# A change to a kernel

A Trainium2 kernel in raw Bass. Each change is traced through the code before it is run; then its result is given, and at the end why.

## The inputs

From the reference program:

~~~python
D_MODEL = 1024
BATCH = 1
SEQ = 256
DEPTH = 2
GRID_W = 64
CTX_LEN = 256
HEAD_DIM = 64
ATTN_SCALE = HEAD_DIM ** -0.5
BLOCK = 128
N_MIX_HEADS = D_MODEL // HEAD_DIM
A_HEADS = N_MIX_HEADS // 2
A_KV_HEADS = A_HEADS // 4
A_WINDOW = 128
B_HEADS = N_MIX_HEADS - A_HEADS
NA_KH_MAX = 8
NA_KW = 16
NA_QCOLS = 16
NA_KCOLS = 32
C_HEADS = D_MODEL // (2 * HEAD_DIM)
C_VDIM = 2 * HEAD_DIM
ROPE_THETA = 10000.0
ROPE_AXIS_DIM = HEAD_DIM // 2
FF_DIM = 256 * math.ceil(8 * D_MODEL / (3 * 256))
N_EXPERTS = 8
TOP_K = 2
EXPERT_FF = 7 * D_MODEL // 2
LN_EPS = 1e-5
N_EVEN = (DEPTH + 1) // 2
N_ODD = DEPTH // 2
DN_ALPHA = (2 * DEPTH) ** 0.25
DN_BETA = (8 * DEPTH) ** -0.25
MASK_VALUE = -1e30
A_Q = A_HEADS * HEAD_DIM
A_KV = A_KV_HEADS * HEAD_DIM
B_W = B_HEADS * HEAD_DIM
AB_SPLITS = [A_Q, A_Q + A_KV, A_Q + 2 * A_KV, A_Q + 2 * A_KV + B_W, A_Q + 2 * A_KV + 2 * B_W]
AB_IN = A_Q + 2 * A_KV + 3 * B_W
AB_OUT = A_Q + B_W
C_QK = C_HEADS * 2 * HEAD_DIM
~~~

The reference program's inputs, by name, type and shape:

~~~text
x: float32 [1, 256, 1024]
c: float32 [1, 1024]
ctx: float32 [1, 256, 1024]
c_ctx: float32 [1024]
w_mod: float32 [2, 1024, 6144]
b_mod: float32 [2, 6144]
ln_g: float32 [2, 2, 1024]
ln_b: float32 [2, 2, 1024]
w_in_ab: float32 [1, 1024, 2304]
w_out_ab: float32 [1, 1024, 1024]
sink_a: float32 [1, 8]
rpb_b: float32 [1, 8, 15, 31]
w_in_c: float32 [1, 1024, 3072]
w_out_c: float32 [1, 1024, 1024]
lam_c: float32 [1, 4, 64]
subln_c: float32 [1, 128]
w_ffn_up: float32 [1, 1024, 5632]
w_ffn_down: float32 [1, 2816, 1024]
w_router: float32 [1, 1024, 8]
w_exp_up: float32 [1, 8, 1024, 7168]
w_exp_down: float32 [1, 8, 3584, 1024]
~~~

## The kernel

This version passes the check below. Parts that the changes do not touch are left out, as marked.

~~~python
import math
from contextlib import ExitStack
import numpy as np
import concourse.bass as bass
from concourse import mybir
F32 = mybir.dt.float32
F32R = mybir.dt.float32r
U32 = mybir.dt.uint32
I32 = mybir.dt.int32
ALU = mybir.AluOpType
ACT = mybir.ActivationFunctionType
AX = mybir.AxisListType
P = 128
D = 1024
KT = D // P
SEQ = 256
CTX = 256
BLK = 4
TOK = BLK * P
DEPTH = 2
HD = 64
GRID_W = 64
ROWS = SEQ // GRID_W
# ... lines 24 to 34 left out
EFF = 3584
EFT = EFF // P
# ... lines 37 to 41 left out
CW = 2048
# ... lines 43 to 46 left out
LANE = 32
RING = 4
MRING = 8
DR = 2 * ROWS - 1
DC = 2 * NKW - 1
ZL = 2 * GRID_W - 1
C_ID, C_ROT, C_MA, C_MB, C_COS, C_SIN, C_IOTA = 0, 128, 256, 768, 832, 1088, 1344
C_ALL = 1352
NS = 3
BIG = 2 * P
SMALLS = NS * LANE
PARTS = SEQ // LANE
NC = NE * PARTS
# ... lines 60 to 96 left out
def item_constants():
# ... lines 98 to 102 left out
    cm[:, M_SUM:M_SUM + LANE] = np.tile(np.eye(LANE, dtype=np.float32), (P // LANE, 1))
# ... lines 104 to 121 left out
def trunk(nc, x, ctx_in, vecs, consts, item_consts, w_mod, ln_g, ln_b, w_in_ab, w_out_ab, sink_a, rpb, w_in_c,
          w_out_c, lam_c, subln, w_up, w_down, w_router, w_eup, w_edown, out):
    ctx = ExitStack()
    with ctx:
        base = 16512
        def sb(name, shape, dt, off):
            return nc.alloc_sbuf_tensor_at(name, shape, dt, offset=base + off)
        def sem(name):
            return ctx.enter_context(nc.semaphore(name))
        K = 1024
        X = sb("X", [P, BLK, D], F32, 0)
        HH = sb("HH", [P, KT, TOK], F32R, 16 * K)
        HL = sb("HL", [P, KT, TOK], F32R, 32 * K)
        ROWS_AT = sb("ROWS_AT", [P, KT, TOK], F32, 32 * K)
        RAW = sb("RAW", [P, RING, CW], F32, 48 * K)
        WH = sb("WH", [P, 2, CW], F32R, 80 * K)
        WL = sb("WL", [P, 2, CW], F32R, 96 * K)
        CN = sb("CN", [P, C_ALL], F32, 112 * K)
        o = 112 * K + 5440
        assert 4 * C_ALL <= 5440
        ZERO = sb("ZERO", [P, 512], F32, o); o += 2048
        VT = sb("VT", [P, 160], F32, o); o += 640
        ST = sb("ST", [P, KT, LANE], F32, o); o += 1024
# ... lines 145 to 150 left out
        R0 = 125 * K
        assert o <= R0, o
        F = sb("F", [P, KT, TOK], F32, R0)
        ROWS_PRE = sb("ROWS_PRE", [P, 2, 512], F32, R0 + 58 * K)
        RAWF = sb("RAWF", [P, 2, CW], F32, R0 + 16 * K)
        QT = sb("QT", [P, 8, TOK], F32, R0)
        KTT = sb("KTT", [P, 8, TOK], F32, R0 + 16 * K)
        V0 = sb("V0", [P, BLK, 640], F32, R0 + 32 * K)
        BIAS = sb("BIAS", [P, 2, B_HEADS, SEQ], F32, R0 + 42 * K)
        V1 = sb("V1", [P, BLK, D], F32, R0 + 32 * K)
        TQ = sb("TQ", [P, P], F32, R0 + 48 * K)
        S = sb("S", [P, 2, 4, 512], F32, R0 + 58 * K)
# ... lines 163 to 165 left out
        OSB = sb("OSB", [P, D], F32, R0 + 78 * K)
        OSBX = sb("OSBX", [P, D], F32, R0 + 52 * K)
# ... lines 168 to 170 left out
        GT = sb("GT", [P, FT, TOK], F32, R0)
        GH = sb("GH", [P, 2, 4, TOK], F32R, R0 + 44 * K)
        GL = sb("GL", [P, 2, 4, TOK], F32R, 16 * K)
        T = sb("T", [P, 2, 512], F32, R0 + 60 * K)
        SUMH = sb("SUMH", [P, 2, 4, CTX], F32R, R0 + 44 * K)
        SUML = sb("SUML", [P, 2, 4, CTX], F32R, R0 + 52 * K)
        DIFH = sb("DIFH", [P, 4, CTX], F32R, R0 + 64 * K)
        DIFL = sb("DIFL", [P, 4, CTX], F32R, R0 + 68 * K)
        COMB = sb("COMB", [P, 512], F32, R0 + 80 * K)
        COMC = ZERO
        GATE = sb("GATE", [P, 2, D], F32, R0 + 64 * K)
        LNR = sb("LNR", [P, 2, D], F32, R0 + 72 * K)
        TMP = sb("TMP", [P, 512], F32, R0 + 80 * K)
        WR = sb("WR", [P, KT, LANE], F32, 113 * K)
        LSUM = sb("LSUM", [P, SEQ], F32, R0 + 48 * K)
        NST = EFT // 4
# ... lines 187 to 189 left out
        WITH2 = 4
        GATHERS = (3, 4)
        order = [(who, "u", st, kq) for st in range(NST) for who, kq in up_order]
        order += [(who, "d", st, 0) for st in range(NST) for who in (0, 1, "big", 2)]
# ... lines 194 to 200 stand in the diff
        THREES = 5
        order1 = [(0, "u", st, kq) for st in range(LEAD) for kq in range(4)]
        st0, j0 = SINGLE
        order1 += [(j0, "u", st0, 0), (j0, "u", st0, 1), ("big", "u", 0, 0), (j0, "u", st0, 2), (j0, "u", st0, 3)]
        for p, ((st0, j0), (st1, j1)) in enumerate(PAIRS[:THREES]):
            for (st, j), kqs, big in (((st0, j0), (0, 1), 0), ((st0, j0), (2, 3), None), ((st1, j1), (0,), 1),
                                      ((st1, j1), (1, 2), 2), ((st1, j1), (3,), None)):
                order1 += [(j, "u", st, kq) for kq in kqs]
                if big is not None:
                    order1.append(("big", "u", *divmod(1 + 3 * p + big, 4)))
        for n, ((st0, j0), (st1, j1)) in enumerate(PAIRS[THREES:]):
            st = 4 + n
            order1 += [(j0, "u", st0, 0), ("big", "u", st, 0), (j0, "u", st0, 1), ("big", "u", st, 1),
                       (j0, "u", st0, 2), (j0, "u", st0, 3), ("big", "u", st, 2), (j1, "u", st1, 0), (j1, "u", st1, 1),
                       (j1, "u", st1, 2), ("big", "u", st, 3), (j1, "u", st1, 3)]
        assert 1 + 3 * THREES == 4 * 4 and len(PAIRS) - THREES == NST - 4
        assert sorted(map(str, order1)) == sorted(map(str, order[:len(order1)]))
        order1 += order[len(order1):]
        CPI = len(order)
        BPI = 6 * NST
# ... lines 221 to 226 stand in the diff
        FS = sb("FS", [P, KT, NS * LANE], F32, 0)
        SEL = sb("SEL", [P, 2, NS * P], F32, 3 * K)
        GA = sb("GA", [P, EFT, BIG], F32, 16 * K)
        HE = sb("HE", [P, KT, BIG], F32R, 44 * K)
        LE = sb("LE", [P, KT, BIG], F32R, 52 * K)
        TH = sb("TH", [P, 2, 4, BIG], F32R, 44 * K)
        BH = sb("BH", [P, 2, CW], F32R, 60 * K)
        RAWA = sb("RAWA", [P, 4, CW], F32, 76 * K)
        RAWAL = sb("RAWAL", [P, 4, CW], F32R, 76 * K)
        GATE3 = sb("GATE3", [P, D], F32, R0 + 32 * K)
        TMP3 = sb("TMP3", [P, 512], F32, R0 + 36 * K)
        BACK = sb("BACK", [P, NS, 2 * P], F32, 112 * K + 512)
        BACKR = sb("BACKR", [P, NS, 2 * P], F32R, 112 * K + 512)
        YG = sb("YG", [P, NS - 1, 512], F32, 0)
        YLB = sb("YLB", [P, NS, 512], F32R, 32 * K)
# ... lines 242 to 250 stand in the diff
        GS = sb("GS", [P, NS, EFT, LANE], F32, R0 + 40 * K)
        o = R0 + 40 * K + 4 * NS * EFT * LANE
        MT = sb("MT", [P, 2, 512], F32, o); o += 4096
        AF = sb("AF", [P, 2, 512], F32, o); o += 4096
        TL = sb("TL", [P, 2, 4, BIG], F32R, 52 * K)
        SSIL = sb("SSIL", [P, NS, P], F32, o); o += 4 * NS * P
        assert o <= R0 + 60 * K
# ... lines 258 to 271 stand in the diff
            return FR0[:, k, :] if k < 4 else FR1[:, k - 4, :] if k < 6 else FR2[:, k - 6, :]
        TOKEN_PARTS = (((0, FR0),), ((4, FR1), (6, FR2)))
        MX = lambda g: SM[:, (g % 2) * 8:(g % 2) * 8 + 8]
        MM = lambda g: SM[:, 16 + (g % 2) * 4:20 + (g % 2) * 4]
# ... lines 276 to 298 left out
        POS = SR[:, 144:288].rearrange("p (b c) -> p b c", b=2)
# ... lines 300 to 308 left out
        def mod_row(u):
            if u < MOD_PRE:
                return ROWS_PRE[:, u, 0:256].rearrange("p (h q) -> p h q", h=2)
            return ROWS_AT[:, 4 + u % 2 * 2:6 + u % 2 * 2, TOK - P:TOK]
# ... lines 313 to 339 left out
        for st in range(FT // 2):
# ... lines 341 to 354 left out
        C_OUT1 = len(chunks)
# ... lines 356 to 361 left out
        for part in (("mod", 0), ("mod", 1), ("mod", 2), ("weight", 0), ("mod", 3), ("weight", 1),
                     ("mod", 4), ("mod", 5), ("mod", 6), ("mod", 7)):
            loads.append(part)
            m_next += part[0] == "mod"
# ... lines 366 to 371 left out
        assert m_next == MOD_UNITS * MQ
        early = [("weight", 0), ("weight", 1)]
        pos = {key: i for i, key in enumerate(key for key in loads if key not in early)}
        def raw(kind, c):
            if (kind, c) in early:
                return RAWF[:, c, :]
            return RAW[:, pos[kind, c] % RING, :]
        def landed(kind, c):
            if (kind, c) in early:
                return s_early[c], 16
            return s_landed[pos[kind, c] % RING], 16 * (pos[kind, c] // RING + 1)
        def kview(kind, t):
            k = {"s": 8, "m": 4, "h": 2}[kind]
            return t[:, 0:CW // 2 if kind == "h" else CW].rearrange("p (k n) -> p k n", k=k)
        def width(c):
            return CW // 2 if chunks[c][0] == "h" else CW
        s_const = sem("constants_landed")
        s_x = [sem(f"x_half_landed{half}") for half in range(2)]
        s_small = sem("small_inputs_landed")
        s_wr = sem("router_weights_landed")
# ... lines 392 to 398 stand in the diff
        s_lo = sem("weights_lo_ready")
        s_khalf = sem("first_contraction_half_used")
        s_fold = sem("norm_rows_folded")
        s_vt = sem("vectors_transposed")
# ... lines 403 to 441 left out
        s_lnr3 = sem("last_norm_rows_landed")
# ... lines 443 to 488 left out
        s_ini = sem("expert_buffers_cleared")
# ... lines 490 to 499 left out
        s_sused = sem("small_chunk_used")
# ... lines 501 to 622 left out
        def rope_tiles(l, i):
            if l == 0:
                tiles = {0: [(QT, 0), (QT, 1)], 1: [(QT, 2), (QT, 3)], 2: [(KTT, 0), (KTT, 1)]}.get(i, [])
                return [(2 * i + j, *t) for j, t in enumerate(tiles)]
            if i >= 8:
                return []
            return [(N_ROPE0 + 2 * i + j, QT if i < 4 else KTT, 2 * (i % 4) + j) for j in range(2)]
        N_ROPE0, N_ROPE = 6, 6 + 16
        def projection(l):
            every, lat = slice(0, TOK), slice(CTX, TOK)
            plan = []
            if l == 0:
                for i in range(2):
                    plan.append([(every, QT[:, 2 * i + j, :]) for j in range(2)])
                plan.append([(every, "keys of A")] + [(slice(P, 2 * P), V0[:, b, 0:P]) for b in range(BLK)])
                for i in range(2):
                    plan.append([(every, QT[:, 4 + 2 * i + j, :]) for j in range(2)])
# ... lines 640 to 642 left out
            else:
                for i in range(4):
                    plan.append([(slice(0, SEQ), QT[:, 2 * i + j, lat]) for j in range(2)])
# ... lines 646 to 650 left out
            return [(c0 + i, tiles) for i, tiles in enumerate(plan)]
        used = []
        t, kh_n, y_n = 0, 0, 0
        for l in range(2):
            for c, tiles in projection(l):
                t += len(tiles)
                kh_n += not tiles
                used.append((s_qps, t) if tiles else (s_khalf, kh_n))
            for nh in range(2):
                kh_n += 1
                y_n += len(ln_blocks(2 * l))
                used += [(s_khalf, kh_n), (s_yps, y_n)]
            if l == 0:
                used += [(s_up, 2), (s_up, 4)]
                used += [(s_prod, PROD * g + n) for g in range(FT // 2 - 1) for n in (5, 7)]
                used += [(s_dn, nh * (DU + 3) + u + 1 + 3 * (u == DU - 1)) for nh, u, _, _ in units]
        assert len(used) == C_MOE and t == NT0 + NT1
        block = ctx.enter_context(nc.Block())
        def ring_of(q, i):
# ... lines 670 to 693 stand in the diff
                q, ahead = q + CPI, 0
            else:
                ahead = 1
            if q in bigs:
                return s_bused, i * BPI + ((ahead - 1) * BPI + bigs.index(q) + 1)
            return s_sused, i * SPI + (ahead * SPI + smalls.index(q) + 1)
        def big_place(a, i):
            return (big_at1 if isinstance(i, int) else big_at)[a]
        def big_turn_bank(st, s):
            return 7 if (st, s) == (NST - 1, 1) else 6
        def unit_at(st, j, i):
            if isinstance(i, int) and st < LEAD:
                return UNITS1.index((st, j))
# ... lines 707 to 709 left out
        def small_used(who, what, st, h, i):
            if isinstance(i, int):
                return s_sused, i * SPI + (SPI + small_at1.index(order1.index((who, what, st, h))) + 1)
            return s_sused, i * SPI + (SPI + small_at.index(order.index((who, what, st, h))) + 1)
        def last_load(eng):
            eng.wait_ge(s_tab, 1)
            return eng.value_load(TAB[0:1, 0:1], min_val=1, max_val=NE - 1)
        @block.sync
        def _(sp):
            sp.dma_start(VR[:, :], vecs[0:112, :]).then_inc(s_const, 16)
            sp.dma_start(VRN[:, :], vecs[112:160, :]).then_inc(s_const, 16)
            sp.dma_start(CN[:, :], consts).then_inc(s_const, 16)
            def load_tokens(half):
                cols = slice(half * 512, (half + 1) * 512)
                for b in range(2):
                    sp.dma_start(X[:, b, cols], ctx_in[0, b * P:(b + 1) * P, cols]).then_inc(s_x[half], 16)
                    sp.dma_start(X[:, 2 + b, cols], x[0, b * P:(b + 1) * P, cols]).then_inc(s_x[half], 16)
            load_tokens(0)
            def load_mod(m):
                sp.dma_start(raw("mod", m), w_mod[m // MQ, m % MQ]).then_inc(landed("mod", m)[0], 16)
            order_of = {v: k for k, v in pos.items()}
            for what, c in loads:
                if (what, c) not in early and pos[what, c] >= RING:
                    before, cb = order_of[pos[what, c] - RING]
                    sp.wait_ge(s_lo if before == "weight" else s_modused, cb + 1)
                if what == "mod":
                    load_mod(c)
                else:
                    kind, src = chunks[c]
                    sp.dma_start(kview(kind, raw(what, c)), src).then_inc(landed(what, c)[0], 16)
                if (what, c) == ("weight", 1):
                    load_tokens(1)
# ... lines 742 to 748 stand in the diff
                    who, what, st, h = (order1 if isinstance(i, int) else order)[q]
                    if (what == "d") != (phase == "down"):
                        continue
                    if who not in e:
                        n = 3 if who == "big" else who
                        e[who] = sp.value_load(TAB[0:1, bass.ds(i + (TE + n * NI), 1)], min_val=0, max_val=NE - 1)
                    if not isinstance(i, int) or ring_of(q, i) >= MRING:
                        sp.wait_ge(*chunk_used(ring_before(q, i), i))
                    if what == "d":
                        src = w_edown[bass.ds(e[who], 1), h, st]
# ... lines 759 to 783 stand in the diff
                load_experts(i + 1, "up")
            load_experts(last_i, "down")
            sp.wait_ge(*chunk_used(2 - MRING, last_i + 1))
            sp.dma_start(LNR3[:, 0, :], ln_g[1, 1].partition_broadcast(P)).then_inc(s_lnr3, 16)
            sp.dma_start(LNR3[:, 1, :], ln_b[1, 1].partition_broadcast(P)).then_inc(s_lnr3, 16)
            for n, (b, half) in enumerate(((2, 0), (2, 1), (3, 0), (3, 1))):
                cols = slice(half * 512, (half + 1) * 512)
                sp.wait_ge(s_fin, n + 1)
                sp.dma_start(out[0, (b - 2) * P:(b - 1) * P, cols], X[:, b, cols]).then_inc(s_out, 16)
            sp.wait_ge(s_out, 64)
        @block.gpsimd
        def _(gp):
            gp.memset(ZP[:, :], 0.0).then_inc(s_zp, 1)
            gp.memset(ZERO[:, :], 0.0).then_inc(s_zero, 1)
            gp.memset(ST[:, :, 2:LANE], 0.0).then_inc(s_stz, 1)
            gp.dma_start(SINK[:, :], sink_a[0].partition_broadcast(P)).then_inc(s_small, 16)
            gp.dma_start(LAMP[:, :], lam_c[0].rearrange("a b -> (a b)").partition_broadcast(P)).then_inc(s_small, 16)
            gp.dma_start(SUBC[:, :], subln[0].rearrange("(p o) -> p o", o=1)).then_inc(s_small, 16)
            gp.wait_ge(s_zp, 1)
            for h in range(B_HEADS):
                gp.dma_start(ZP[h * DR:(h + 1) * DR, GRID_W - NKW:GRID_W - NKW + DC],
                             rpb[0, h, KH_MAX - ROWS:KH_MAX - ROWS + DR]).then_inc(s_zpl, 16)
            gp.wait_ge(s_zpl, 16 * B_HEADS)
            gp.wait_ge(s_modused, MQ * MOD_PRE)
            rows = ZP[:, 0:ZL]
            gp.dma_start(fbias, rows.unsqueeze(1).to_broadcast([B_HEADS * DR, GRID_W, ZL])).then_inc(s_fb, 16)
            gp.wait_ge(s_fb, 16)
            fb = fbias.rearrange("(h r) c z -> r h (c z)", h=B_HEADS)
            for r in range(ROWS):
                for kr in range(ROWS):
                    src = fb[kr - r + ROWS - 1][:, GRID_W - 1:GRID_W - 1 + GRID_W * (ZL - 1)]
                    src = src.rearrange("h (c y) -> c h y", y=ZL - 1)[:, :, 0:GRID_W]
                    p0 = (r % 2) * GRID_W
                    gp.dma_start(BIAS[p0:p0 + GRID_W, r // 2, :, kr * GRID_W:(kr + 1) * GRID_W], src)\
                        .then_inc(s_bl, 16)
            for p in range(3):
                if p % 2 == 0:
                    gp.wait_ge(s_otr, 16 if p == 0 else 20)
                else:
                    gp.wait_ge(s_ln, ln_before[p])
                gp.dma_start(LNR[:, 0, :], ln_g[p // 2, p % 2].partition_broadcast(P)).then_inc(s_lnr, 16)
                gp.dma_start(LNR[:, 1, :], ln_b[p // 2, p % 2].partition_broadcast(P)).then_inc(s_lnr, 16)
                if p == 2:
                    gp.dma_start(CM[:, :], item_consts).then_inc(s_cm, 16)
                    gp.memset(WR[:, :, :], 0.0).then_inc(s_wz, 1)
                    gp.wait_ge(s_wz, 1)
                    gp.dma_start(WR[:, :, 0:NE], w_router[0].rearrange("(k p) e -> p k e", p=P)).then_inc(s_wr, 16)
            gp.wait_ge(s_lnr, 96)
            gp.wait_ge(s_xh, ln_before[2] + 2)
# ... lines 833 to 840 stand in the diff
            def mm3(ps, ah, al, bh, bl, start, stop):
                mm(ps, ah, bh, start=start, stop=False)
                mm(ps, ah, bl, start=False, stop=False)
                return mm(ps, al, bh, start=False, stop=stop)
# ... lines 845 to 850 left out
            def mod_columns(u):
                pe.wait_ge(s_modrow, u + 1)
                bank, at = column_place(u)
                for h in range(2):
                    last = nc.tensor.transpose(PS[:, bank, at + h * P:at + (h + 1) * P], mod_row(u)[:, h, :], ident)
                last.then_inc(s_modcol, 1)
            def mod_chunk(m):
                u, q = divmod(m, MQ)
                bank, at = mod_place(u)
# ... lines 860 to 863 left out
                for k in range(2):
                    for j in range(4):
                        last = mm(PS[j * LANE:(j + 1) * LANE, bank, at:at + 256], ST[:, 2 * q + k, :], w[:, k, j, :],
# ... lines 867 to 925 left out
            def h_halves():
                for n, b in enumerate(ln_blocks(0)):
# ... lines 928 to 938 left out
                    for dt in range(KT):
                        bank, at = half_place(1, turn, dt)
# ... lines 941 to 944 left out
            def turn_latents(n):
# ... lines 946 to 950 left out
                for dt in range(KT):
                    bank, at = half_place(2, 0, dt)
# ... lines 953 to 956 left out
            def turn_context(part):
# ... lines 958 to 962 left out
                for dt in range(4 * part, 4 * part + 4):
                    bank, at = half_place(2, 1, dt)
# ... lines 965 to 1075 left out
            def attention0():
# ... lines 1077 to 1079 left out
                def scores(gi, b, g, units):
                    nk = n_keys(0, b)
                    for j in units:
# ... lines 1083 to 1085 left out
                        qt, half, kt = head_of(0, g, j)
# ... lines 1087 to 1136 left out
            def attention1():
                pe.wait_ge(s_qdr, NT0 + NT1)
                pe.wait_ge(s_rope, N_ROPE)
                def scores(i):
                    gi, (b, g) = NG0 + i, groups[1][i]
                    for j in range(4):
                        if i >= 1:
                            pe.wait_ge(s_exp, 4 * (gi - 1) + j + 1)
                        qt, half, kt = head_of(1, g, j)
# ... lines 1146 to 1350 left out
            def gather_small(dt):
                n = (NS - 1) * LANE
                for b in range(2):
                    last = mm(PS[:, 6, dt * n:(dt + 1) * n], X[:, 2 + b, dt * P:(dt + 1) * P],
                              SEL[:, b, LANE:SMALLS], start=(b == 0), stop=(b == 1))
                if dt == KT - 1:
                    last.then_inc(s_gat, 2)
            def gather(half):
                for dt in range(4 * half, 4 * half + 4):
                    at = dt % 4 * SMALLS
                    for b in range(2):
                        last = mm(PS[:, 2 + half, at:at + SMALLS], X[:, 2 + b, dt * P:(dt + 1) * P],
                                  SEL[:, b, 0:SMALLS], start=(b == 0), stop=(b == 1))
                last.then_inc(s_gat, 1)
            def scatter_split(bank, b, j, start, last_half=False):
                lo = YLB[:, j, :] if last_half else YLO[:, j, :] if j < 2 else YLX[:, :]
                at = BACKR[:, j, b * P:(b + 1) * P]
                mm(PS[:, bank, :], at, YSH[:, j, :], start=start, stop=False)
                return mm(PS[:, bank, :], at, lo, start=False, stop=(j == NS - 1))
# ... lines 1370 to 1380 left out
            def experts():
                def phases(i):
                    first = isinstance(i, int)
                    def big_up(st, kq):
                        a = 4 * st + kq
                        if st == 0 and kq % 2 == 0:
                            pe.wait_ge(s_he, i * 2 + (kq // 2 + 1))
# ... lines 1388 to 1393 left out
                        for g in range(2):
                            if kq == 0 and st >= 1:
                                pe.wait_ge(s_bmul if g else s_bsil, i * (2 * NST) + 2 * st)
                            if kq == 0 and st == 0 and g and not first:
                                pe.wait_ge(s_bsum, i * 4)
                            for k in range(2):
                                kt = kq * 2 + k
                                for s in range(2):
                                    sl = slice(s * P, (s + 1) * P)
                                    last = mm3(PS[:, 2 * g + s, :], HE[:, kt, sl], LE[:, kt, sl],
                                               wh[:, k, g, :], wl[:, k, g, :], kt == 0, kt == KT - 1)
                        last.then_inc(s_bused, 1)
                    def small_up(st, j, kq):
                        n = unit_at(st, j, i)
                        q = (order1 if first else order).index((j, "u", st, kq))
                        if kq == 0:
# ... lines 1410 to 1413 left out
                        if n == 0:
                            if first:
                                pe.wait_ge(s_gf0, kq + 1)
                            else:
                                pe.wait_ge(s_gev, i * 2 + (kq // 2 + 1))
# ... lines 1419 to 1430 stand in the diff
                        pe.wait_ge(s_sev, i * UPI + (n + 1))
                        if n >= 1:
                            pe.wait_ge(s_smul, i * UPI + n)
# ... lines 1434 to 1451 left out
                    def back_turn(part):
                        if part == 0:
# ... lines 1454 to 1457 left out
                        for m in range(4 * part, min(4 * part + 4, 2 * NS)):
# ... lines 1459 to 1477 left out
                    def small_down(nh, st, j, more):
                        q = order.index((j, "d", st, nh))
# ... lines 1480 to 1487 left out
                        pe.wait_ge(*expert_landed(q, i))
                        w = kview("m", expert_raw(q, i))
                        for k in range(4):
                            last = mm(PS[k * LANE:(k + 1) * LANE, 4 + j, :], GS[:, j, st * 4 + k, :], w[:, k, :],
                                      start=(st == 0), stop=(st == NST - 1))
                        last.then_inc(s_sused, 1)
                    def up_head():
                        for kq in range(4):
                            small_up(0, 0, kq)
# ... lines 1497 to 1565 left out
                    def up():
# ... lines 1567 to 1665 left out
        def _(act):
            fn = nc.scalar.activation
            done = [0]
            def split(upto):
                for c in range(done[0], min(upto, C_MOE)):
                    act.wait_ge(*landed("weight", c))
                    if c >= 2:
                        act.wait_ge(*used[c - 2])
# ... lines 1674 to 1678 left out
            def mod_row_out(u):
                bank, at = mod_place(u)
# ... lines 1681 to 1777 left out
            def attention1():
# ... lines 1779 to 1789 left out
                def squares(i):
                    q, g = i // 4, i % 4
                    act.wait_ge(s_osb, i + 1)
                    for h in range(2):
                        at = 2 * g + h
                        fn(TQ[:, :], osb1(q)[:, at * P:(at + 1) * P], ACT.Square,
                           accum_out=SS(q)[:, at:at + 1]).then_inc(s_sqa, 1)
# ... lines 1797 to 1842 left out
            def modulate(h, turn, dts):
                l, seg = h // 2, 3 * (h % 2)
                half, toks = half_tokens(h, turn)
                for dt in dts:
                    act.wait_ge(s_hps, h_before[h] + turn * KT + min(dt // 2 * 2 + 2, KT))
                    bank, at = half_place(h, turn, dt)
# ... lines 1849 to 1892 left out
            def product_hi(i):
                nh, u, nk, k0 = units[i]
                if i >= 2:
                    act.wait_ge(*used[C_DN + i - 2])
                act.wait_ge(s_mul, min(k0 + nk, FT))
                fn(down_hi(i)[:, 0:nk, :], GT[:, k0:k0 + nk, :], ACT.Copy).then_inc(s_gh, 1)
            def token_sum_hi(n):
# ... lines 1900 to 1902 left out
                dst, src = ((SUMH[:, 0], F[:, 4:8, CTX:TOK]), (DIFH[:, :, :], F[:, 0:4, CTX:TOK]),
                            (SUMH[:, 1], F[:, 0:4, 0:CTX]), (HH[:, 0:4, CTX:TOK], F[:, 4:8, 0:CTX]))[n]
                fn(dst, src, ACT.Copy).then_inc(s_shi, 1)
            def quarter_hi(n):
# ... lines 1907 to 1911 left out
                elif m in WEIGHT_SUMS:
                    act.wait_ge(s_wsum, 4 * g + WEIGHT_SUMS.index(m) + 1)
# ... lines 1914 to 1971 left out
            act.wait_ge(*used[C_MOE - 1])
            def gathered(i, half):
                act.wait_ge(s_gat, i * 2 + (half + 1))
                for dt in range(4 * half, 4 * half + 4):
                    at = dt % 4 * SMALLS
# ... lines 1977 to 1979 left out
            def tokens_hi(i, kh):
                if not isinstance(i, int):
                    act.wait_ge(s_bused, i * BPI + (kh - 1))
                elif kh == 1:
                    act.wait_ge(s_hfv, KT // 2)
                for k, src in TOKEN_PARTS[kh]:
                    n = src.shape[1]
                    last = fn(HE[:, k:k + n, :], src[:, :, :], ACT.Copy)
                last.then_inc(s_heh, 1)
            def out_hi(j, nh, i):
                if nh == 0:
                    act.wait_ge(s_back01, i + 1)
                act.wait_ge(*small_used(j, "d", NST - 1, nh, i))
# ... lines 1993 to 1996 left out
            for dt in range(KT):
                act.wait_ge(s_gfp, dt // 4 + 1)
                last = fn(FS[:, dt, 0:LANE], PS[:, dt // 4, dt % 4 * LANE:(dt % 4 + 1) * LANE], ACT.Identity,
# ... lines 2000 to 2002 left out
            def gathered_small():
                n = (NS - 1) * LANE
                act.wait_ge(s_gat, 2)
                for dt in range(KT):
                    last = fn(FS[:, dt, LANE:NS * LANE], PS[:, 6, dt * n:(dt + 1) * n], ACT.Identity,
                              bias=MODC[:, 1, 24 + dt, 0:1], scale=MODC[:, 1, 32 + dt, 0:1])
                last.then_inc(s_gev, 2)
            def phases(i):
                def big_hi(a):
                    act.wait_ge(*expert_landed(big_place(a, i), i))
                    if a >= 2 or not isinstance(i, int):
                        act.wait_ge(s_bused, i * BPI + (a - 1))
                    fn(BH[:, a % 2, :], expert_raw(big_place(a, i), i), ACT.Copy).then_inc(s_bhi, 1)
# ... lines 2016 to 2031 left out
                def small_copy(st, j):
                    n = unit_at(st, j, i)
                    act.wait_ge(*small_used(j, "u", st, 3, i))
# ... lines 2035 to 2042 left out
                def back_copy(part):
                    act.wait_ge(s_gtp, i * 2 + (part + 1))
                    n = 2 - part
                    fn(BACK[:, 2 * part:2 * part + n, :],
# ... lines 2047 to 2055 stand in the diff
                    gathered_small()
                    small_silu(2, 0)
                    big_hi(0)
                    small_copy(3, 0)
# ... lines 2060 to 2063 left out
                def up_pairs():
                    small_silu(LEAD - 1, 0)
                    big_hi(1)
                    small_copy(*SINGLE)
                    before = SINGLE
                    for p, ((st0, j0), (st1, j1)) in enumerate(PAIRS[:THREES]):
                        a = 1 + 3 * p
                        small_silu(*before)
# ... lines 2072 to 2090 left out
                        before = (st1, j1)
                    for p, (u0, u1) in enumerate(PAIRS[THREES:]):
                        a = 4 * (4 + p)
                        small_silu(*before)
# ... lines 2095 to 2103 left out
                        before = u1
                def up():
                    if isinstance(i, int):
# ... lines 2107 to 2171 left out
        def _(dve):
# ... lines 2173 to 2191 left out
            for l in range(DEPTH):
                for seg in (1, 4):
                    at = VT[:, l * 48 + seg * 8:l * 48 + seg * 8 + 8]
                    link(v.tensor_scalar(at, at, 1.0, None, ALU.add))
            def mod_columns(u):
                dve.wait_ge(s_modcol, u + 1)
                bank, at = column_place(u)
# ... lines 2199 to 2202 left out
                else:
                    l, seg = divmod(u, 6)
                    cols = MODC[:, l, seg * 8:seg * 8 + 8, :].rearrange("p (h j) s -> p h j s", h=2)
                    at = l * 48 + seg * 8
# ... lines 2207 to 2696 left out
            pos = POS[:, :, 0:NC].rearrange("p b (e t) -> p b e t", t=PARTS)
# ... lines 2698 to 2719 left out
            v.tensor_copy(TAB[:, TE:TE + n], PS[0:1, 3, 72:72 + n]).then_inc(s_tab, 1)
# ... lines 2721 to 2745 left out
            def tokens_lo(i, kh):
                dve.wait_ge(s_heh, i * 2 + (kh + 1))
                for k, src in TOKEN_PARTS[kh]:
                    n = src.shape[1]
                    last = v.tensor_tensor(LE[:, k:k + n, :], src[:, :, :], HE[:, k:k + n, :].bitcast(F32), ALU.subtract)
                last.then_inc(s_he, 1)
# ... lines 2752 to 2758 left out
            def add_back(part, bank, count):
                dve.wait_ge(s_sc2, count)
                v.tensor_tensor(ACC[part][:, :], ACC[part][:, :], PS[:, bank, :], ALU.add).then_inc(s_myd, 1)
# ... lines 2762 to 2784 left out
            def last_sums(i):
                gate = GATE3[:, 512:1024]
                e = slot_loads(i, TE, NE - 1, (NS,))[NS]
                def small_last(j):
                    dve.wait_ge(*small_used(j, "d", NST - 1, 1, i))
# ... lines 2790 to 2801 left out
                dve.wait_ge(*small_used(NS - 1, "d", NST - 1, 1, i))
# ... lines 2803 to 2813 left out
                for n in range(2):
                    xb = X[:, 2 + n, :]
                    link(v.scalar_tensor_tensor(xb, xb, MV[:, n, 0:1], LNR3[:, 0, :], ALU.subtract, ALU.mult))
                    dve.wait_ge(s_std, 11 + n)
                    link(v.reciprocal(RS[:, n:n + 1], SQ[:, n:n + 1]))
                    for h in range(2):
                        cols = slice(h * 512, (h + 1) * 512)
                        v.scalar_tensor_tensor(X[:, 2 + n, cols], X[:, 2 + n, cols], RS[:, n:n + 1], LNR3[:, 1, cols],
# ... lines 2822 to 2830 left out
            def phases(i):
                first = isinstance(i, int)
                def big_lo(a):
                    dve.wait_ge(s_bhi, i * BPI + (a + 1))
                    v.tensor_tensor(expert_low(big_place(a, i), i), expert_raw(big_place(a, i), i), BH[:, a % 2, :].bitcast(F32),
# ... lines 2836 to 2850 left out
                    v.tensor_tensor(GS[:, j, 4 * st:4 * st + 4, :].rearrange("p (a h) t -> p h a t", h=2),
                                    PS[:, 7, 0:256].rearrange("p (h a t) -> p h a t", h=2, a=4)[:, :, 2:4, :],
                                    SSIL[:, j, :].rearrange("p (h a t) -> p h a t", h=2, a=2),
                                    ALU.mult).then_inc(s_smul, 1)
# ... lines 2855 to 2865 stand in the diff
                    big_lo(1)
                    before = SINGLE
                    for p, ((st0, j0), (st1, j1)) in enumerate(PAIRS[:THREES]):
                        a = 1 + 3 * p
                        small_product(*before)
# ... lines 2871 to 2880 left out
                        before = (st1, j1)
                    for p, (u0, u1) in enumerate(PAIRS[THREES:]):
                        a = 4 * (4 + p)
                        small_product(*before)
# ... lines 2885 to 2891 left out
                        big_product(4 + p)
                        before = u1
                    small_product(*before)
                def up():
# ... lines 2896 to 2901 stand in the diff
                            small_product(st - 1, 2)
                        big_lo(4 * st + 1)
                        if st == 0:
                            dve.wait_ge(s_bsum, i * 4)
# ... lines 2906 to 2919 left out
                def down(more):
# ... lines 2921 to 2945 left out
                    if more:
                        half_lo(0, 1, i)
                        half_lo(1, 1, i)
                        tokens_lo(i + 1, 0)
                        phases(i + 1)[2](0)
                        big_sum(1, i)
                        tokens_lo(i + 1, 1)
                        half_lo(2, 1, i)
                return up, down, big_lo
# ... lines 2955 to 2963 left out
def in_chunks(w, axes):
    w = w.transpose(axes)
    return np.ascontiguousarray(w).reshape(*w.shape[:-2], CW)
# ... lines 2967 to 2994 left out
~~~

## The check

Each version is built for the chip and then run in the instruction-level simulator with its race detector on. The run must end, and the outputs must be finite and agree with the reference within bounds. A version can fail by a data race, a semaphore race, a deadlock, NaN or inf, wrong values, a read of memory that it has not written, or a refusal by the build. The simulator fills memory that was never written with NaN and refuses most reads of bytes that still belong to an earlier tile.

## Change 1, to the kernel above

~~~diff
--- before.py
+++ after.py
@@ -194,7 +194,6 @@
         order += [(who, "d", st, 1) for st in range(NST) for who in (0, "big", 1, 2)[:4 if st < WITH2 else 3]]
         order += [(2, "d", st, 1) for st in range(WITH2, NST)]
         LEAD = 4
-        aside = (0, 1, 2, 3, 12, 13, 14, 15)
         UNITS1 = [(st, 0) for st in range(LEAD)] + [(st, j) for st in range(LEAD) for j in (1, 2)]
         SINGLE, *PAIRS = UNITS1[LEAD:] + [(st, j) for st in range(LEAD, NST) for j in range(NS)]
         PAIRS = [PAIRS[n:n + 2] for n in range(0, len(PAIRS), 2)]
@@ -221,6 +220,10 @@
         SPI = CPI - BPI
         big_at = [q for q, o in enumerate(order) if o[0] == "big"]
         small_at = [q for q, o in enumerate(order) if o[0] != "big"]
+        late = [order1.index((0, "u", LEAD, kq)) for kq in range(2)]
+        statics = [*range(4 * LEAD), *late]
+        aside = (4, 5, 6, 7, 8, 13, 14, 15, *late)
+        last_loaded_first = (5, 14, *late, 4, 13, 6, 7, 8, 15)
         big_at1 = [q for q, o in enumerate(order1) if o[0] == "big"]
         small_at1 = [q for q, o in enumerate(order1) if o[0] != "big"]
         assert CPI % MRING == 0 and len(big_at) == BPI
@@ -242,9 +245,8 @@
         FR0 = sb("FR0", [P, 4, SEQ], F32, R0 + 36 * K)
         FR1 = sb("FR1", [P, 2, SEQ], F32, 6 * K)
         FR2 = sb("FR2", [P, 2, SEQ], F32, 112 * K + 512 + NS * 2 * P * 4 + 2048)
-        ASIDE = [sb(f"ASIDE{n}", [P, CW], F32, at) for n, at in
-                 enumerate((48 * K, 56 * K, 64 * K, 16 * K,
-                            R0 + 40 * K + 4 * NS * EFT * LANE, 24 * K, 32 * K, R0 + 72 * K))]
+        HHW = sb("HHW", [P, KT, TOK], F32, 16 * K)
+        HLW = sb("HLW", [P, KT, TOK], F32, 32 * K)
         RAWB = sb("RAWB", [P, MRING - 4, CW], F32, R0)
         RAWBL = sb("RAWBL", [P, MRING - 4, CW], F32R, R0)
         LNR3 = sb("LNR3", [P, 2, D], F32, R0 + 16 * K)
@@ -258,14 +260,18 @@
         CM = sb("CM", [P, CM_ALL], F32, R0 + 60 * K)
         o = R0 + 60 * K + 4 * CM_ALL + (-4 * CM_ALL) % 32
         SR = sb("SR", [P, 368], F32, o); o += 4 * 368
-        TAB = sb("TAB", [1, 96], I32, o); o += 4 * 96
+        TAB = sb("TAB", [1, 96], I32, 112 * K + 5440 + 2048 + 640)
         SST = sb("SST", [P, 3, 256], F32, o)
         YLX = sb("YLX", [P, 512], F32R, o); o += 3072
+        LATE = [sb(f"LATE{n}", [P, 8, 256], F32, o + n * 4 * CW) for n in range(2)]
+        assert o + 8 * CW <= R0 + 82624 + 2048
         YLO = sb("YLO", [P, NS - 1, 512], F32R, o)
         o += 4096
         YS = sb("YS", [P, NS, 512], F32, o)
         YSH = sb("YSH", [P, NS, 512], F32R, o); o += 6144
         assert o <= R0 + 82624, o - R0
+        ASIDE = [sb(f"ASIDE{n}", [P, 8, 256], F32, at) for n, at in
+                 enumerate((48 * K, 56 * K, 64 * K, R0 + 40 * K + 4 * NS * EFT * LANE))]
         o = 112 * K + 512 + NS * 2 * P * 4
         ACC = [sb(f"ACC{i}", [P, 512], F32, at) for i, at in enumerate((108 * K, 110 * K, R0 + 82624, o))]
         def expert_tokens(k):
@@ -392,7 +398,7 @@
         s_landed = [sem(f"raw_landed{i}") for i in range(RING)]
         s_early = [sem(f"first_weights_landed{i}") for i in range(2)]
         s_mland = [sem(f"expert_raw_landed{i}") for i in range(MRING)]
-        s_aside = s_landed[0:3] + [sem(f"first_expert_aside_landed{n}") for n in range(3, len(aside))]
+        s_aside = s_landed + s_early + [sem(f"first_expert_aside_landed{n}") for n in range(RING + 2, len(aside))]
         s_stz = sem("silu_c_pad_zeroed")
         s_modused = sem("mod_chunk_used")
         s_hi = sem("weights_hi_ready")
@@ -670,24 +676,32 @@
             if isinstance(i, int):
                 return q - sum(at < q for at in aside)
             return q - len(aside)
+        static_place = {0: QT[:, :, 0:CTX], 1: QT[:, :, CTX:TOK], 4: HLW[:, :, 0:CTX], 5: HLW[:, :, CTX:TOK],
+                        6: ASIDE[0][:, :, :], 7: ASIDE[1][:, :, :], 8: ASIDE[2][:, :, :],
+                        13: HHW[:, :, 0:CTX], 14: HHW[:, :, CTX:TOK], 15: ASIDE[3][:, :, :],
+                        late[0]: LATE[0][:, :, :], late[1]: LATE[1][:, :, :]}
         def expert_raw(q, i):
-            if isinstance(i, int) and q in aside:
-                return ASIDE[aside.index(q)][:, :]
             slot = ring_of(q, i) % MRING
             return RAWB[:, slot, :] if slot < 4 else RAWA[:, slot - 4, :]
+        def up_columns(q, i):
+            if isinstance(i, int) and q in static_place:
+                return static_place[q]
+            return expert_raw(q, i).rearrange("p (c n) -> p c n", c=8)
         def expert_low(q, i):
             slot = ring_of(q, i) % MRING
             return RAWBL[:, slot, :] if slot < 4 else RAWAL[:, slot - 4, :]
         def expert_landed(q, i):
             if isinstance(i, int) and q in aside:
-                n = aside.index(q)
-                return s_aside[n], 16 + (16 * len(range(n, len(pos), RING)) if n < 3 else 0)
+                n = last_loaded_first.index(q)
+                before = len(range(n, len(pos), RING)) if n < RING else 1 if n < RING + 2 else 0
+                return s_aside[n], 16 * before + 16
             r = ring_of(q, i)
             return s_mland[r % MRING], i * (16 * CPI // MRING) + 16 * (r // MRING + 1)
         def ring_before(q, i):
             if not isinstance(i, int):
                 return q - MRING
-            return [n for n in range(CPI) if n not in aside][ring_of(q, i) - MRING]
+            before = [n for n in range(CPI) if n not in aside][ring_of(q, i) - MRING]
+            return 1 if before == 0 else before
         def chunk_used(q, i):
             bigs, smalls = (big_at1, small_at1) if isinstance(i, int) else (big_at, small_at)
             if q < 0:
@@ -742,7 +756,8 @@
             def load_static(q):
                 who, what, st, kq = order1[q]
                 assert (who, what) == (0, "u") and (q in aside or ring_of(q, 0) < MRING)
-                sp.dma_start(expert_raw(q, 0), w_eup[0, st, kq]).then_inc(expert_landed(q, 0)[0], 16)
+                src = w_eup[0, st, kq].rearrange("p (c n) -> p c n", c=8)
+                sp.dma_start(up_columns(q, 0), src).then_inc(expert_landed(q, 0)[0], 16)
             def load_experts(i, phase, qs=range(CPI)):
                 e = {}
                 for q in qs:
@@ -759,25 +774,29 @@
                     else:
                         src = w_eup[bass.ds(e[who], 1), st, h]
                     sp.dma_start(expert_raw(q, i), src.rearrange("e p n -> p (e n)")).then_inc(expert_landed(q, i)[0], 16)
+            sp.wait_ge(*used[C_OUT1 - 1])
+            for q in (0, 4, 13):
+                load_static(q)
             sp.wait_ge(s_sc, 4 * (NG0 + NG1))
-            for q in (4, 5, 6, 7):
+            for q in (1, 2, 3):
                 load_static(q)
             for c in range(C_OUT1, C_MOE):
                 slot = pos["weight", c] % RING
                 if slot < 3:
                     sp.wait_ge(s_lo, c + 1)
-                    load_static(slot)
+                    load_static(6 + slot)
                 if c == C_OUT1 + 1:
                     sp.wait_ge(s_otp, 4)
-                    load_static(12)
+                    load_static(15)
             sp.wait_ge(s_lo, C_MOE)
             sp.wait_ge(*used[C_MOE - 1])
-            for q in (3, 8, 9, 10, 11, 13, 14):
+            for q in (5, 9, 10, 11, 12, 14):
                 load_static(q)
             sp.wait_ge(s_ln, ln_before[3])
-            load_static(15)
+            for q in late:
+                load_static(q)
             sp.wait_ge(s_tab, 1)
-            load_experts(0, "up", range(4 * LEAD, CPI))
+            load_experts(0, "up", [q for q in range(CPI) if q not in statics])
             last_i = last_load(sp)
             with sp.Fori(0, last_i) as i:
                 load_experts(i, "down")
@@ -833,8 +852,11 @@
             gp.wait_ge(s_hps, h_before[3] + 4)
             gp.tensor_tensor(X[:, 3, :], X[:, 3, :], LNR[:, 0, :], ALU.mult).then_inc(s_gpx, 1)
             gp.wait_ge(s_sel, 1)
-            for part in range(4):
+            gp.wait_ge(*small_used(0, "u", LEAD - 1, 3, 0))
+            for part in (0, 1, 3):
                 gp.memset(ACC[part][:, :], 0.0).then_inc(s_ini, 1)
+            gp.wait_ge(*small_used(0, "u", LEAD, 1, 0))
+            gp.memset(ACC[2][:, :], 0.0).then_inc(s_ini, 1)
         @block.tensor
         def _(pe):
             mm = nc.tensor.matmul
@@ -1419,12 +1441,12 @@
                         if first and n == UNITS1.index((0, 1)) and kq == 0:
                             pe.wait_ge(s_gev, 2)
                         pe.wait_ge(*expert_landed(q, i))
-                        w = expert_raw(q, i).rearrange("p (k a n) -> p k a n", k=2, a=4)
+                        w = up_columns(q, i)
                         for k in range(2):
                             kt = 2 * kq + k
                             for a in range(4):
                                 last = mm(PS[a * LANE:(a + 1) * LANE, sum_bank(n), 0:256],
-                                          FS[:, kt, j * LANE:(j + 1) * LANE], w[:, k, a, :],
+                                          FS[:, kt, j * LANE:(j + 1) * LANE], w[:, 4 * k + a, :],
                                           start=(kt == 0), stop=(kt == KT - 1))
                         last.then_inc(s_sused, 1)
                     def small_turn(n):
@@ -2047,9 +2069,9 @@
                        PS[:, 6, 0:n * 2 * P].rearrange("p (n q) -> p n q", n=n), ACT.Copy).then_inc(s_gtc, 1)
                 def up_head():
                     small_copy(0, 0)
-                    tokens_hi(i, 0)
                     small_copy(1, 0)
                     small_silu(0, 0)
+                    tokens_hi(i, 0)
                     tokens_hi(i, 1)
                     small_copy(2, 0)
                     small_silu(1, 0)
@@ -2855,11 +2877,10 @@
                 def up_head():
                     small_product(0, 0)
                     tokens_lo(i, 0)
+                    tokens_lo(i, 1)
                     small_product(1, 0)
-                    tokens_lo(i, 1)
                     small_product(2, 0)
                     big_lo(0)
-                    dve.wait_ge(s_ini, 4)
                     select_weighted(i)
                 def up_pairs():
                     small_product(LEAD - 1, 0)
@@ -2896,6 +2917,7 @@
                     if first:
                         up_head()
                         up_pairs()
+                        dve.wait_ge(s_ini, 4)
                         return
                     for st in range(NST):
                         if st >= 1:
~~~

### Trace

**Step 1. The hunks.**
- Old `aside` goes. `late`, `statics`, a ten-entry `aside` and `last_loaded_first` come in.
- `ASIDE` shrinks to four; `HHW` (16K) and `HLW` (32K) alias HH and HL.
- `TAB` moves to 112K+8128. `LATE` is two 8 KiB tiles after SST.
- `s_aside` reuses `s_landed` and `s_early`.
- `static_place`, `up_columns`, `expert_landed` and `ring_before` change; so do the static loads on sync.
- gpsimd clears ACC after waits on `s_sused`.
- PE reads `up_columns`; ACT and DVE reorder `up_head`; the `s_ini` wait moves to the end of the first `up`.

**Step 2. Indices.** NST is 7. The up part of `order` has 7·16 = 112 chunks and the down parts 28 + 28, so CPI = 168. In `order1`, 0..15 are the lead units, 16..20 SINGLE with its big chunk, and each three-big pair takes 11. PAIRS[3] = ((3,2),(4,0)) starts at 54, so (0,u,4,0) is 59 and (0,u,4,1) is 61. `late` = [59, 61], and `aside` has ten entries: 4..8, 13, 14, 15, 59, 61.

**Step 3. Ring positions.** Chunks 0,1,2,3,9,10,11,12 get positions 0..7; 16 gets 8; from 62 on the position is q−10. In the loop `q - len(aside)` is also q−10. Chunk 112 gets 102, slot 6. The last, 167, gets 157, slot 5; the next item's 0 gets −10, slot 6. Its landing count is 336 + 16·(−2+1) = 320. Slot 6 received positions 6..150, 19 loads = 304, so 320 is the next one. These counts agree.

**Step 4. Do chunks 0 and 1 collide with slot 0?** Both lie in column halves of QT, R0..R0+16K, which spans RAWB slots 0 and 1. Chunk 16 loads slot 0. `return 1 if before == 0 else before` makes it wait for chunk 1, and PE finishes 0 earlier. Chunk 17 waits for 1 too. That is enough.

**Step 5. Landing semaphores.** Chunks 5, 14, 59, 61 take `s_landed[0..3]` with the earlier landings counted; they load after `s_lo >= C_MOE`. Chunks 4 and 13 take `s_early` at 32, past the single 16. The other four have their own: 6 + 4 = 10, matching `len(aside)`. No earlier wait can be met by the new increments.

**Step 6. HLW, HE and LE.** HLW rows 6 and 7 are 44K..48K, and HE is 44K..52K. ACT now runs `small_copy(1, 0)` before `tokens_hi(i, 0)`, and it waits for small chunk (0,u,1,3), index 7. This covers 4, 5, 6 and 7. LE (52K..60K) is written after `s_heh`. BH slot 0 (60K..68K) meets chunk 8 at 64K; `small_copy(2, 0)` waits for index 11 before `big_hi(0)`. GA (16K..44K) takes big products, whose matmuls follow chunks 0..15 on PE. These aliases close.

**Step 7. Early loads.** Chunks 0, 4, 13 load after `used[C_OUT1 - 1]`, the last projection chunk of layer 1. Their destinations are the context columns of QT, HL and HH; layer 1 projects queries only to `lat`. Some attention lines are left out, so other use of those context columns cannot be checked. Chunk 1, the latent half of QT, waits for `s_sc`. The operands are [128,8,256] on both sides, and `w[:, 4 * k + a, :]` names the same columns as the old k, a split.

**Step 8. LATE and ACC.** LATE[1] can reach R0+84672, over ACC[2] at R0+82624. gpsimd clears ACC[2] only after `small_used(0, "u", LEAD, 1, 0)`, chunk 61. The end is 16512 + 128000 + 84672 = 229184 bytes, under 229376. CM_ALL is not shown, so the new assert cannot be evaluated. The LATE loads wait for `s_ln`, as the load over LNR did before. TAB at 112K+8128..8512 lies past FR2, which ends at 112K+7680.

**Step 9. Can `s_ini` deadlock?** gpsimd needs PE to reach chunk 61; DVE issues `up_head` and `up_pairs` before `dve.wait_ge(s_ini, 4)`. ACC is added to in `add_back`. The body of `select_weighted` is left out. In DVE's head, `tokens_lo(i, 1)` needs ACT's second `tokens_hi`, which follows `small_copy(1, 0)` and `small_silu(0, 0)`; neither printed order needs DVE's second product. No cycle appears.

**Step 10. Which fixed slot numbers depended on eight asides?** The ring shift went from q−8, which keeps q modulo 8, to q−10, which does not. After the last down phase sync has, unchanged:
`sp.wait_ge(*chunk_used(2 - MRING, last_i + 1))`
then two DMAs into `LNR3`. LNR3 is `[P, 2, D]` F32 at R0+16K, 8 KiB: exactly RAWB slot 2. The argument is −6; `chunk_used` takes q + CPI = 162 of the last item. Under the old map 162 had position 154, slot 2, the right chunk. Now 162 has position 152, slot 0.

Slot 2 now last holds position 154, chunk 164.

**Step 11. Does that wait still cover chunk 164?** The tail of `order`: 140..155 are four groups of four; 156..164 are (0, big, 1) for st 4, 5, 6; 165..167 are (2,d,4..6). So 162 = (0,d,6,1), 163 is big, 164 = (1,d,6,1). The wait is on `s_sused` at the count of 162. Chunk 164's own increment is one higher, since 163 counts on `s_bused`. PE reads `expert_raw(164)` in `small_down` after that. Nothing later helps: the loads of 165, 166, 167 wait for 157, 158, 159. Hence the LNR3 DMAs may be issued while 164 has not been read, or not even landed. The Trainium skill on DMA says that two DMAs are unordered without a wait on the completion semaphore, so the LNR3 write is also unordered with the load of 164 itself.

**Step 12. Weighing.** The race at R0+16K is present on every schedule, because no semaphore path links the read of 164 to the LNR3 writes. Wrong values could follow, but the race detector would meet the accesses first. The unseen CM_ALL assert and hidden attention scratch are lesser doubts. The forecast is a data race between the LNR3 loads and the last use of RAWB slot 2.

Verdict before the run: it fails with a data race (chance of passing: 4 in 100).

### Result

The version failed with a data race.

~~~text
RaceCondition: Single-core race (core 0)
WRITE(LNR3_120) without proper synchronization with prior op READ(RAWB_118) which is PE instruction #8940, but this WRITE is only synchronized with PE instructions through #8939. The current op is SDMA packets on HWDGE queue of SP (qSPDynamicHW) engines 0,1,2,3,4,5,6,7,8,9,10,11,12,13,14,15 (#458 on engine 0).
Prior Instruction I-13926 :  PE Matmult wait:S[expert_raw_landed2]>=R[PE_tmp_13918] out=[dt.float32@PS_set+2560:[[4096, 32], [1, 512]]] in=[dt.float32@RAWB_118_set+4096:[[8192, 128], [1, 512]], dt.float32@GS_121_set+1664:[[2688, 128], [1, 32]]] start_tensor_calc=False stop_tensor_calc=True tile_size=(128, 32) tile_position=(0, 0) 
Current Instruction I-3012 :  SP DMACopy wait:S[small_chunk_used]>=R[SP_tmp_3009] out=[dt.float32@LNR3_120_set:[[2048, 128], [1, 1024]]] in=[dt.float32@in_ln_g_set+3072:[[0, 128], [1, 1024]]] queue=qSPDynamicHW mode=Copy oob_is_err=True cce_op=AluOpType.bypass single_packet=False ant_dge_precooked=True  update:S[last_norm_rows_landed]+=16
~~~

## Trying a fix

Steps 10 and 11 found it. PE #8940 reads `RAWB` at +4096, slot 2, with `GS` at +1664: chunk 164, (1,d,6,1), `k` 0. SP's `LNR3` write is synchronized only through #8939. The fixed 2 must follow `len(aside)`, now ten.

~~~diff
--- before.py
+++ after.py
@@ -803,5 +803,5 @@
                 load_experts(i + 1, "up")
             load_experts(last_i, "down")
-            sp.wait_ge(*chunk_used(2 - MRING, last_i + 1))
+            sp.wait_ge(*chunk_used((2 + len(aside)) % MRING - MRING, last_i + 1))
             sp.dma_start(LNR3[:, 0, :], ln_g[1, 1].partition_broadcast(P)).then_inc(s_lnr3, 16)
             sp.dma_start(LNR3[:, 1, :], ln_b[1, 1].partition_broadcast(P)).then_inc(s_lnr3, 16)
~~~

(2 + 10) % 8 - 8 is -4, and -4 + 168 is 164, a small chunk of the last item at position 154, slot 2. Its `s_sused` count follows its landing and all four reads, and `LNR3` fills exactly that slot. With eight asides the expression gives the old -6. PE reaches the count without `LNR3`, so no deadlock is expected. A fault later in the last sums, in left-out lines, remains the main risk. Chance of passing: 88 in 100.

The patched version passed the check.

The pass confirms that waiting for chunk 164 cures the fault in the simulator; the patched version was not run on a chip. `LNR3` keeps its place, and all of change 1 stays. What is given up is the overlap between the norm-row loads and the last uses of slot 2, which was the race itself. The printed lines show no other place to mend, and the later last sums, the risk the forecast named, passed too.

## Why change 1 failed

The deciding rule, from the code and the message, is that where only a wait orders an overwrite behind another engine's reads, that wait must cover the last reader of the bytes to be overwritten. Before the change the shift was eight from chunk 16 of the first item on, and so for every chunk of a down phase, which kept each such ring position equal to its chunk modulo `MRING`. The fixed index 2 therefore named both the slot under `LNR3` and the chunk that used it last.

A chip would be harmed too (not run): the engines synchronise only through semaphores, so the weights of a live matmul could be overwritten by norm rows.

The trace in hindsight. The forecast was right, by the real cause. Step 10 decided it: "Now 162 has position 152, slot 0", against `LNR3` on slot 2. Step 11 supplied the reader, chunk 164. Both hold when the order tail, the ring positions and the landing counts are recounted.

The pass of the patched version settles, for the simulator, the doubts on the `CM_ALL` assert, the context columns of QT, HL and HH, and `s_ini`; all of these are unchanged there. Steps 7, 8 and 9 rested partly on left-out lines. The trace also named the `LNR3` write as unordered with the load of 164. The message does not report that pair, and the new wait closes it as well, because PE counts chunk 164 as used only after its load has landed.

To carry over. When a change alters how many chunks bypass a ring, recompute the slot of every fixed ring index, such as `2 - MRING`, and check that the chunk it waits for is still the last user of the bytes to be reused. A shift of eight kept the slots modulo `MRING`; a shift of ten does not.
